# A change to a kernel

A Trainium2 kernel in raw Bass. Each change is traced through the code before it is run; then its result is given, and at the end why.

## The inputs

From the reference program:

~~~python
D_MODEL = 1024
BATCH = 1
SEQ = 1024
DEPTH = 2
GRID_W = 64
CTX_LEN = 256
N_MIXERS = 2
D_INNER = D_MODEL
HEAD_DIM = 64
N_HEADS = D_INNER // HEAD_DIM
N_FGROUPS = 8
FGROUP_DIM = D_INNER // N_FGROUPS
LORA_DECAY = 64
LORA_ICLR = 64
LORA_VRES = 32
N_DIR = 2
N_TSHIFT = 6
N_FOURIER = (DEPTH + 1) // 2
N_RWKV = DEPTH // 2
RMS_EPS = 1e-6
GN_EPS = 64e-5
kernel_name = "fnet_rwkv7_sandwich_adaln_prefix_trunk"
_drawn_inputs = setup_inputs
def setup_inputs(seed: int = 0) -> dict:
    key = jax.random.key(seed)
    ks = iter(jax.random.split(key, 40))
    nrm = lambda shape, s: jax.random.normal(next(ks), shape, jnp.float32) * s
    nv = max(N_RWKV - 1, 0)
    return {
        "x": nrm((BATCH, SEQ, D_MODEL), 1.0),
        "c": nrm((BATCH, D_MODEL), 1.0),
        "ctx": nrm((BATCH, CTX_LEN, D_MODEL), 1.0),
        "c_ctx": nrm((D_MODEL,), 1.0),
        "mod_w": nrm((DEPTH, D_MODEL, 3 * D_MODEL), D_MODEL ** -0.5),
        "mod_b": nrm((DEPTH, 3 * D_MODEL), 0.02),
        "norm_pre": 1.0 + nrm((DEPTH, D_MODEL), 0.05),
        "norm_post": 1.0 + nrm((DEPTH, D_MODEL), 0.05),
        "f_w_in": nrm((N_FOURIER, D_MODEL, 2 * D_INNER), D_MODEL ** -0.5),
        "f_w_mix": nrm((N_FOURIER, N_FGROUPS, FGROUP_DIM, FGROUP_DIM), FGROUP_DIM ** -0.5),
        "f_b_mix": nrm((N_FOURIER, D_INNER), 0.02),
        "f_w_out": nrm((N_FOURIER, D_INNER, D_MODEL), D_INNER ** -0.5),
        "r_mu": jax.random.uniform(next(ks), (N_RWKV, N_TSHIFT, D_MODEL), jnp.float32),
        "r_w_in": nrm((N_RWKV, 4, D_MODEL, D_INNER), D_MODEL ** -0.5),
        "r_w0": jax.random.uniform(next(ks), (N_RWKV, N_DIR, D_INNER), jnp.float32, minval=-3.0, maxval=0.5),
        "r_w1": nrm((N_RWKV, N_DIR, D_MODEL, LORA_DECAY), D_MODEL ** -0.5),
        "r_w2": nrm((N_RWKV, N_DIR, LORA_DECAY, D_INNER), 0.5 * LORA_DECAY ** -0.5),
        "r_a0": nrm((N_RWKV, N_DIR, D_INNER), 0.5),
        "r_a1": nrm((N_RWKV, N_DIR, D_MODEL, LORA_ICLR), D_MODEL ** -0.5),
        "r_a2": nrm((N_RWKV, N_DIR, LORA_ICLR, D_INNER), LORA_ICLR ** -0.5),
        "r_v0": nrm((nv, D_INNER), 0.5),
        "r_v1": nrm((nv, D_MODEL, LORA_VRES), D_MODEL ** -0.5),
        "r_v2": nrm((nv, LORA_VRES, D_INNER), LORA_VRES ** -0.5),
        "r_k_k": 1.0 + nrm((N_RWKV, D_INNER), 0.1),
        "r_k_a": 1.0 + nrm((N_RWKV, D_INNER), 0.1),
        "r_r_k": nrm((N_RWKV, N_HEADS, HEAD_DIM), 0.1),
        "r_ln_w": 1.0 + nrm((N_RWKV, D_INNER), 0.05),
        "r_ln_b": nrm((N_RWKV, D_INNER), 0.01),
        "r_w_out": nrm((N_RWKV, D_INNER, D_MODEL), D_INNER ** -0.5),
    }
def setup_inputs(seed=0):
    import zlib
    import numpy as np
    out = dict(_drawn_inputs(seed))
    spreads = {}
    factors = {'f_b_mix': 3.676, 'r_ln_w': 2.852, 'r_ln_b': 40.768}
    for name, (base, spread) in spreads.items():
        noise = np.random.default_rng([zlib.crc32(name.encode()), seed]).standard_normal(out[name].shape)
        drawn = base * np.exp(spread * noise) if base else spread * noise
        out[name] = __import__('jax').numpy.asarray(drawn.astype(out[name].dtype))
    for name, factor in factors.items():
        out[name] = (out[name] * factor).astype(out[name].dtype)
    return out
~~~

## The kernel

This version passes the check below. Parts that the changes do not touch are left out, as marked.

~~~python
from contextlib import ExitStack
import numpy as np
import concourse.bass as bass
from concourse import mybir
F32 = mybir.dt.float32
I32 = mybir.dt.int32
AX = mybir.AxisListType.X
ALU = mybir.AluOpType
ACT = mybir.ActivationFunctionType
P = 128
D = 1024
KT = D // P
# ... lines 13 to 15 left out
HD = 64
LORA = 64
NDIR = 2
CH = 128
NCH = T // CH
# ... lines 21 to 35 left out
def lat(a):
    return slice(CTX + a, CTX + LAT)
def build(nc, A):
    es = ExitStack()
    with es:
# ... lines 41 to 88 left out
        def mod_pre(v, l, c, done):
            v.scalar_tensor_tensor(pre_s[:, l, :, c], mod[:, l, KT:2 * KT, c], 1.0, vcol("norm_pre", l * KT, KT), ALU.add, ALU.mult).then_inc(done, 1)
        def mod_post(v, l, c, done):
            v.tensor_tensor(post_s[:, l, :, c], mod[:, l, 2 * KT:3 * KT, c], vcol("norm_post", l * KT, KT), ALU.mult).then_inc(done, 1)
        def post_diag(v, layer, c, diag, done):
            v.tensor_tensor(diag, ident[:].unsqueeze(1).broadcast_to([P, KT, P]),
                            post_s[:, layer, :, c].unsqueeze(2).broadcast_to([P, KT, P]), ALU.mult).then_inc(done, 1)
# ... lines 96 to 108 left out
        with ExitStack() as ph:
# ... lines 110 to 160 left out
            AFFINE = ((1, slice(0, CTX)), (0, slice(CTX, CTX + HALF)), (0, slice(CTX + HALF, T)))
            with nc.Block() as block:
# ... lines 163 to 281 left out
                def _(v):
                    v.memset(ps[:, 0, :], 0.0).then_inc(cleared, 1)
                    v.wait_ge(vec_in, 16)
                    v.tensor_scalar(kam[:], vcol("k_a", 0, KT), -1.0, 1.0, ALU.mult, ALU.add).then_inc(scaled, 1)
                    v.tensor_scalar(nkk[:], vcol("k_k", 0, KT), -1.0, None, ALU.mult).then_inc(scaled, 1)
                    v.wait_ge(cond_sig, 1)
                    v.tensor_tensor(cond[:].rearrange("p k c -> p c k"), vec[:, 0:2 * KT].rearrange("p (c k) -> p c k", c=2),
                                    sig[:].rearrange("p (c k) -> p c k", c=2), ALU.mult).then_inc(cond_ready, 1)
# ... lines 290 to 293 left out
                    for k in range(KT):
                        v.wait_ge(x_in[k], 16)
                        v.tensor_tensor(h0[:, k, :], xt[:, k, :], rstd[:], ALU.mult).then_inc(xn_ready, 1)
# ... lines 297 to 311 left out
                    for c, r in AFFINE:
                        for k in range(1, KT, 2):
                            v.tensor_scalar(h0[:, k, r], h0[:, k, r], pre_s[:, 0, k, c:c + 1], mod[:, 0, k, c:c + 1], ALU.mult, ALU.add).then_inc(h_dve, 1)
# ... lines 315 to 328 left out
                    def gated(g, i, a, n, z):
                        v.wait_ge(zs_out, g * 3 + i)
                        v.tensor_tensor(zb[:, 0, a:a + n], zsig[:, a:a + n], z, ALU.mult).then_inc(z_out, 1)
                    for g in range(KT):
# ... lines 333 to 378 left out
                        v.scalar_tensor_tensor(fgo[:, g, :], fb[:], vcol("f_b_mix", g), zb[:, 0, :], ALU.add, ALU.mult).then_inc(fg_out, 1)
# ... lines 380 to 498 left out
        with ExitStack() as ph:
# ... lines 500 to 517 left out
            cols = lambda t: slice(t * P, t * P + P)
            def shift_ctx(v, done, i):
# ... lines 520 to 529 left out
                v.scalar_tensor_tensor(fgo[:, :, a:b], nbc[:, :, a:b], 0.5, h[:, :, a:b], ALU.mult, ALU.subtract).then_inc(done, 1)
# ... lines 531 to 533 left out
            with nc.Block() as block:
# ... lines 535 to 668 left out
                def _(v):
                    def scaled(n):
# ... lines 671 to 675 left out
                        v.scalar_tensor_tensor(t1[n % 2][:], oband(n), rs[:, 0, n:n + 1], postb[:, cnd(ORDER[n])], ALU.mult, ALU.mult).then_inc(o_used, 1)
                    def diag(n):
# ... lines 678 to 682 left out
                        v.scalar_tensor_tensor(dg[n % 4][:], ident[:], rs[:, 1, n:n + 1], ident[:], ALU.mult, ALU.mult).then_inc(dg_ready, 1)
# ... lines 684 to 688 left out
                    def shift_right(t):
# ... lines 690 to 694 left out
                        v.scalar_tensor_tensor(fgo[:, :, cols(t)], n[:], 0.25, h, ALU.mult, ALU.subtract).then_inc(sh_done, 1)
# ... lines 696 to 699 left out
                    for n in range(NT):
# ... lines 701 to 722 left out
                        if n in (7, 8):
                            v.wait_ge(sh_done, 6)
                            for k in range(4 * (n - 7), 4 * (n - 7) + 4):
                                v.scalar_tensor_tensor(wmid[:, k, :], fgo[:, k, 512:1024], vcol("mu", 4 * KT + k), h1[:, k, 512:1024],
                                                       ALU.mult, ALU.add).then_inc(wmixed, 1)
# ... lines 728 to 734 left out
        with ExitStack() as ph:
# ... lines 736 to 743 left out
            sa = [unit(3 + 2 * u, 2).rearrange("p (d t) -> p d t", d=NDIR) for u in range(2)]
            ksum = fo[:, 2, 1, 0:LAT]
            sw, vo = [fo[:, 0], fo[:, 1]], sa
# ... lines 747 to 789 left out
            half = lambda h: slice(h * HD, (h + 1) * HD)
# ... lines 791 to 793 left out
            with nc.Block() as block:
# ... lines 795 to 906 left out
                def _(pe):
# ... lines 908 to 913 left out
                    def up(e, b):
# ... lines 915 to 923 left out
                        for d in range(NDIR):
                            r = slice(d * LORA, (d + 1) * LORA)
# ... lines 926 to 1028 left out
                def _(act):
                    def up_sigmoid(e, b):
# ... lines 1031 to 1041 left out
                        for d in range(NDIR):
                            act.activation((sw, sa)[m][j % 2][:, d, a:a + n], ps[:, 6 + d, 0:n], ACT.Sigmoid,
# ... lines 1044 to 1058 left out
                    def factor(j):
# ... lines 1060 to 1062 left out
                        for d in range(NDIR):
                            act.activation(fo[:, 0, d], sa[j % 2][:, d], ACT.Identity, scale=vcol("k_a", j), bias=kam[:, j:j + 1]).then_inc(am_ready, 1)
# ... lines 1065 to 1139 left out
                def _(g):
                    for j in range(KT):
                        g.wait_ge(k_out, j * 6 + 6)
                        g.wait_ge(am_ready, j * 2 + 2)
                        for d in range(NDIR):
                            g.tensor_tensor(fo[:, 0, d], kn[j % 2], fo[:, 0, d], ALU.mult).then_inc(kd_steps, 1)
# ... lines 1146 to 1165 left out
                def _(v):
                    def mix_in(mu_i, blks, after=None, need=None, out=xt):
                        for b, (a, n) in enumerate(blks):
# ... lines 1169 to 1171 left out
                            for k in range(KT):
                                v.scalar_tensor_tensor(out[:, k, o:o + n], dl[:, k, a:a + n], vcol("mu", mu_i * KT + k), h1[:, k, a:a + n],
                                                       ALU.mult, ALU.add).then_inc(mixed, 1)
                    def k_tile(j):
# ... lines 1176 to 1191 left out
                        for p_, i, o in banks:
                            count(v.scalar_tensor_tensor(o, i, nkk[:, j:j + 1], p_, ALU.mult, ALU.mult))
                        v.wait_ge(up_out, j * 6 + 6)
                        v.wait_ge(kk_steps, j * KK + 6)
                        for d in range(NDIR):
                            count(v.scalar_tensor_tensor(fo[:, 1, d], fo[:, 2, 0], -1.0, sa[j % 2][:, d], ALU.mult, ALU.mult))
# ... lines 1198 to 1204 left out
                    def rk_tile(i):
# ... lines 1206 to 1212 left out
                        v.scalar_tensor_tensor(four_c(rk), four_c(ro[q % 2][m]), vcol("r_k", RTILE(i)), ks[i % 2], ALU.mult, ALU.mult).then_inc(rkc, 1)
                    def bonus_out(i):
# ... lines 1215 to 1217 left out
                        v.tensor_tensor(four_c(bv), ps[:, 3:5, :].rearrange("p b (k t) -> p (b k) t", k=2), vn[i % 2], ALU.mult).then_inc(b_out, 1)
# ... lines 1219 to 1233 left out
                    def gate(q, o):
# ... lines 1235 to 1237 left out
                        v.tensor_tensor(c, gs[i], ps[:, BX[q % 2], :] if o == "21" else c, ALU.mult).then_inc(g_out, 1)
                    def mix_gate(lo, b, i):
                        v.wait_ge(p_mm, part_done(NPAIR - 1, i))
                        cols = slice(CTX + 512 * b, CTX + 512 * b + 512)
                        for k in range(lo, lo + 4):
                            v.scalar_tensor_tensor(xt[:, k, cols], dl[:, k, cols], vcol("mu", 3 * KT + k), h1[:, k, cols], ALU.mult, ALU.add).then_inc(mixed, 1)
# ... lines 1244 to 1319 left out
        NL, NH = LAT // P, KT * 2
# ... lines 1321 to 1326 left out
        every = lambda a: a.unsqueeze(2).broadcast_to([P, NH, HD])
        def load_tile(sp, n, y_in, b_in, g_in):
            tok = slice(ORDER[n] * P, ORDER[n] * P + P)
# ... lines 1330 to 1336 left out
        def centre(v, n):
            return v.scalar_tensor_tensor(heads(y[n % 2][:]), every(sm[n % 2][:]), -1.0 / HD, heads(y[n % 2][:]), ALU.mult, ALU.add)
# ... lines 1339 to 1346 left out
        def by_deviation(v, n):
            return v.tensor_tensor(heads(y[n % 2][:]), heads(y[n % 2][:]), every(sv[n % 2][:]), ALU.mult)
# ... lines 1349 to 1351 left out
        with ExitStack() as ph:
# ... lines 1353 to 1356 left out
            x1 = sb("x1", [P, NL, D])
# ... lines 1358 to 1367 left out
            with nc.Block() as block:
                @block.sync
                def _(sp):
                    sp.dma_start(x1[:], x1_d.rearrange("n p d -> p n d")).then_inc(x_in, 16)
# ... lines 1372 to 1376 left out
                    for n, t in enumerate(ORDER):
                        sp.wait_ge(res, n + 1)
                        sp.dma_start(A["out"][t], x1[:, t]).then_inc(st, 16)
# ... lines 1380 to 1446 left out
                def _(g):
                    post_diag(g, 1, 0, pd[:], pd_ready)
                    for n, t in enumerate(ORDER):
# ... lines 1450 to 1452 left out
                        g.tensor_tensor(x1[:, t], t1[n % 2][:], x1[:, t], ALU.add).then_inc(res, 1)
                @block.vector
                def _(v):
# ... lines 1456 to 1471 left out
                    def gate(n):
                        r = n % 2
                        for i in two:
                            half = slice(i * 4, i * 4 + 4)
# ... lines 1476 to 1478 left out
                            v.tensor_tensor(gl[r][:, half], gl[r][:, half], bi[r][:, half], ALU.add).then_inc(biased, 1)
                            v.wait_ge(biased, n * 2 + i + 1)
                            if n >= 2:
                                v.wait_ge(g_in[r], n // 2 * 16)
                            v.tensor_tensor(gl[r][:, half], gl[r][:, half], gi[r][:, half], ALU.mult).then_inc(gated, 1)
                    def out(n):
                        v.wait_ge(o_root, n + 1)
                        v.reciprocal(rs[:, n:n + 1], rs[:, n:n + 1]).then_inc(o_inv, 1)
                        v.wait_ge(o_inv, n + 1)
                        if n == 0:
                            v.wait_ge(pb_out, 2)
                        v.scalar_tensor_tensor(t1[n % 2][:], oband(n), rs[:, n:n + 1], pb[:], ALU.mult, ALU.mult).then_inc(o_used, 1)
                    means(1)
                    gate(0)
                    norm(1)
                    for n in range(NL + 1):
                        if n:
                            out(n - 1)
                        if n + 1 < NL:
                            gate(n + 1)
                        if n + 2 < NL:
                            means(n + 2)
                            norm(n + 2)
CK = 64
LEVELS = (2, 4, 8, 16, 32)
NMASK = 256 + 128 * len(LEVELS)
SETS = 5
REG = {"r": 0, "st": 128, "sa": 256}
PA = {"g0": 1, "g1": 2, "t2": 3, "m2": 4, "t4": 5}
# ... lines 1508 to 1514 stand in the diff
       "dve_first": [len(DA)] * NCH, "dve_second": [len(DB)] * NCH, "two": [2] * NCH,
       "operands": [4, 4] + [5] * (NCH - 2), "rmask": LAT_ONLY(2), "y": LAT_ONLY(2),
       "state": [2] * (NCH - 1) + [1]}
def count(per, j, cc, i):
    n = PER[per]
    full, rest = divmod(cc, NCH)
    return j * sum(n) + (full * sum(n) + sum(n[:rest]) + i)
def mirror(cc):
    c = cc % NCH
    return cc - c + (1 - c if c < 2 else NCH + 1 - c)
def scan(nc, es, sem, ps, A, fe_d, v_d, y_d, w_last, first, ones, gate_st):
    load_tile, both_ways, head_sums, centre, squares, square_sums, deviation, inverse, by_deviation = first
    ph = es.enter_context(ExitStack())
    def sb(name, shape, dt=F32):
        return ph.enter_context(nc.sbuf_tensor(name, shape, dt))
    two = range(2)
    B4 = 2 * NDIR
    own = lambda h: slice(h * HD, (h + 1) * HD)
    other = lambda h: own(1 - h)
    tab = sb("scan_tab", [P, 576])
    ident, restart = tab[:, 0:64], tab[:, 448:576]
    xmask = [tab[:, 64 + d * 192:256 + d * 192] for d in range(NDIR)]
    maskf = sb("mask_in", [P, NMASK])
    mask = sb("mask", [P, NMASK], I32)
    F = [sb(f"feat{s}", [P, 1792]) for s in two]
    cum = [sb(f"cum{s}", [P, B4, CK]) for s in two]
    E1 = [sb(f"decay{l}", [P, 272]) for l in range(SETS)]
    E3 = [sb(f"growth{s}", [P, B4, CK]) for s in two]
    bk = [sb(f"bk{s}", [P, B4, 2, CK]) for s in two]
    ar, NG, XG = ([sb(f"{n}{l}", [P, B4, 3, CK]) for l in range(SETS)] for n in ("ar", "NG", "XG"))
# ... lines 1545 to 1563 left out
    cum_ready, exp_ready, op_ready, sp_ready = sem("cum_ready"), sem("exp_ready"), sem("operands_ready"), sem("sp_ready")
    pa, pb, pr, psa, pst, py = (sem(n) for n in ("pe_first", "pe_second", "pe_r", "pe_sa", "pe_state", "pe_y"))
# ... lines 1566 to 1568 left out
    is_lat = lambda cc: cc % NCH >= 2
    par = lambda cc: cc % 2
    lng = lambda cc: cc % SETS
    trd = lambda j, cc: (j * NCH + cc) % 3
    flat = lambda t: t.rearrange("p b t -> p (b t)")
    d4 = lambda a: a.rearrange("p (d b) t -> p d b t", d=2)
# ... lines 1575 to 1577 left out
    def chunk_done(eng, j, cc):
        if is_lat(cc):
# ... lines 1580 to 1602 left out
    def decays(cc, rows, lo, ds):
        return E1[lng(cc)][rows, lo:lo + 2 * ds].rearrange("p (d x) -> p d x", d=2)
    def before(cc, rows):
        return decays(cc, rows, 0, 134)[:, :, 0:132].rearrange("p d (b y) -> p d b y", y=66)[:, :, :, 0:CK]
    def upto(cc, rows):
        return decays(cc, rows, 1, 132)[:, :, 0:132].rearrange("p d (b y) -> p d b y", y=66)[:, :, :, 0:CK]
    def pend(cc, rows):
        return decays(cc, rows, 64, 69)[:, :, 0:67:66]
    def pend_turn(c, rows, sub):
        lo, step = (64, 135) if sub == 0 else (130, 3)
        return E1[lng(c)][rows, lo:lo + step + 1:step]
    with nc.Block() as block:
        @block.sync
        def _(sp):
            sp.dma_start(tab[:], A["stab"]).then_inc(tab_in, 16)
            def load_f(j, cc):
                s = par(cc)
                ge(sp, op_ready, count("operands", j, cc - 1, 0))
                sp.dma_start(F[s][:, 0:512], fe_d[j * NCH + cc, :, 0:4].rearrange("p f t -> p (f t)")).then_inc(ld_f[s], 16)
                sp.dma_start(F[s][:, 640:1152], fe_d[j * NCH + mirror(cc), :, 3:7].rearrange("p f t -> p (f t)")).then_inc(ld_f[s], 16)
                if is_lat(cc):
                    sp.dma_start(F[s][:, 512:640], fe_d[j * NCH + cc, :, 7]).then_inc(ld_f[s], 16)
                    sp.dma_start(F[s][:, 1152:1280], fe_d[j * NCH + mirror(cc), :, 7]).then_inc(ld_f[s], 16)
            def load_v(j, cc):
                l = lng(cc)
# ... lines 1628 to 1632 left out
            def store_y(j, c):
                s = par(c)
# ... lines 1635 to 1639 left out
            def period(j, c, ahead):
                if c + 4 >= 0 and (ahead or c + 4 < NCH):
# ... lines 1642 to 1644 left out
                if c + 3 >= 0 and (ahead or c + 3 < NCH):
                    load_v(j, c + 3)
                if c >= 0 and is_lat(c):
# ... lines 1648 to 1650 left out
            for j in range(KT):
                for c in range(0 if j else -4, NCH):
                    period(j, c, j < KT - 1)
                    if j == KT - 1 and c == NCH - 3:
                        sp.wait_ge(y_st[0], KT * 256 - 64)
                        sp.wait_ge(y_st[1], KT * 256 - 128)
                        for u in two:
                            sp.wait_ge(gate_st[u], KT // 4 * 64)
                        load_tile(sp, 0, y0_in, y0_in, y0_in)
                        load_tile(sp, 1, y1_in, y1_in, y1_in)
            sp.wait_ge(wl_in, KT * 16)
            sp.wait_ge(y1_in, 48)
            for s in two:
                sp.wait_ge(y_st[s], KT * 4 * 64)
        @block.gpsimd
        def _(g):
            for l in range(SETS):
                g.memset(E1[l][:], 1.0).then_inc(decay_ones, 1)
            g.wait_ge(tab_in, 16)
            def state_scaled(j, c, sub):
                l = lng(c)
                g.wait_ge(dst, count("two", j, c, sub) + 1)
                g.tensor_tensor(SP[:], S[sub][:], pend_turn(c, slice(0, P), sub).unsqueeze(2).broadcast_to([P, NDIR, CK]), ALU.mult).then_inc(sp_ready, 1)
            def operands(j, cc):
                s, l = par(cc), lng(cc)
                every = slice(0, P)
                fe = lambda rows, lo, x: F[s][rows, lo:lo + 2 * x].rearrange("p (d x) -> p d x", d=2)[:, :, 0:P].rearrange("p d (b t) -> p d b t", b=2)
                g.wait_ge(exp_ready, count("two", j, cc, 2))
                ge(g, pa, count("first", j, cc - 2, PA["g1"]))
# ... lines 1680 to 1697 stand in the diff
        @block.scalar
        def _(act):
            act.activation(warm[:], ones[:, 0:1], ACT.Exp)
            act.wait_ge(decay_ones, SETS)
            act.wait_ge(tab_in, 16)
            def identities(s):
                for e in [MT1[s]] + [TT[k][s] for k in LEVELS]:
                    act.activation(e[:], ident.unsqueeze(1).broadcast_to([P, B4, CK]), ACT.Copy).then_inc(msk, 1)
            identities(0)
            def exps(j, cc):
                s, l = par(cc), lng(cc)
                act.wait_ge(cum_ready, count("two", j, cc, 2))
                chunk_done(act, j, cc - SETS)
                act.activation(E1[l][:, 0:264].rearrange("p (b y) -> p b y", y=66)[:, :, 1:CK + 1], cum[s][:], ACT.Exp, scale=-DECAY).then_inc(exp_ready, 1)
                ge(act, op_ready, count("operands", j, cc - 2, 2))
                act.activation(E3[s][:], cum[s][:], ACT.Exp, scale=DECAY).then_inc(exp_ready, 1)
            def first_n(j, cc, d):
                act.wait_ge(pa, count("first", j, cc, PA[f"g{d}"]))
                act.activation(gout(NG[lng(cc)], d, 0, 2), gall(0, 0, 2), ACT.Copy).then_inc(aa, 1)
            def first_m2(j, cc):
                act.wait_ge(pa, count("first", j, cc, PA["m2"]))
                act.activation(changed(M_cols[par(cc)], 2), changed(ps[:, 4, :], 2), ACT.Copy).then_inc(aa, 1)
            def second(j, cc, name):
                act.wait_ge(pb, count("second", j, cc, PB["mt32" if name == "xt" else name]))
                if name == "xt":
                    act.activation(x_cols(MT[trd(j, cc)]), x_cols(lev(5)), ACT.Copy).then_inc(ab, 1)
                else:
                    k = int(name[1:])
                    act.activation(changed(M_cols[par(cc)], k), changed(ps[:, 5, :], k), ACT.Copy).then_inc(ab, 1)
            def r(j, c, sub):
                act.wait_ge(pr, count("two", j, c, sub + 1))
                act.activation(Rs[sub][:], chain(sub, "r"), ACT.Copy).then_inc(ard, 1)
            def sa(j, c, sub):
                act.wait_ge(psa, count("two", j, c, sub + 1))
                act.activation(SA[sub][:], chain(sub, "sa"), ACT.Copy).then_inc(asa, 1)
            def y(j, c, sub):
                if sub == 0:
                    ge(act, y_st[par(c)], j * 256 + (c - 2) // 2 * 64)
                act.wait_ge(py, count("y", j, c, sub + 1))
# ... lines 1737 to 1766 stand in the diff
                    y(j, c, 1)
                if B_:
                    second(j, c + 1, "xt")
            for j in range(KT):
                for c in range(0 if j else -3, NCH):
                    period(j, c, j < KT - 1)
            act.wait_ge(y0_centred, 1)
            squares(act, 0).then_inc(y0_sq, 1)
            act.wait_ge(y0_sq_sum, 1)
            deviation(act, 0).then_inc(y0_root, 1)
        @block.vector
        def _(v):
            v.wait_ge(tab_in, 16)
            v.memset(S[0][:], 0.0).then_inc(dst, 1)
            def masks():
                v.wait_ge(mask_in, 16)
                v.tensor_copy(mask[:], maskf[:]).then_inc(mask_ready, 1)
                v.wait_ge(mask_ready, 1)
                v.wait_ge(msk, 2 * 6)
            def masked(k, cc, bank):
                lo = 256 + LEVELS.index(k) * 128
                return v.copy_predicated(changed(TT_cols[k][par(cc)], k), runs(mask[:, lo:lo + 128], k), changed(ps[:, bank, :], k))
            def cums(j, cc):
                s = par(cc)
                v.wait_ge(ld_f[s], j * 288 + (cc // NCH * 288 + 32 + cc % NCH // 2 * 64))
                ge(v, exp_ready, count("two", j, cc - 2, 2))
                v.tensor_tensor_scan(flat(cum[s][:, 0:2]), restart, F[s][:, 256:384], 0.0, ALU.mult, ALU.add).then_inc(cum_ready, 1)
                v.tensor_tensor_scan(flat(cum[s][:, 2:4])[:, ::-1], restart, F[s][:, 1024:1152][:, ::-1], 0.0, ALU.mult, ALU.add).then_inc(cum_ready, 1)
            def first_mt1(j, cc):
                s = par(cc)
                v.wait_ge(aa, count("act_first", j, cc, AA["n1"]))
                v.copy_predicated(MT1[s][:], mask[:, 0:256].rearrange("p (b t) -> p b t", b=B4), NG[lng(cc)][:, :, 0, :]).then_inc(da, 1)
            def first_m1(j, cc):
                s = par(cc)
                v.wait_ge(da, count("dve_first", j, cc, DA["mt1"]))
                v.transpose(flat(M[s]), flat(MT1[s][:])).then_inc(da, 1)
            def first_x(j, cc, d):
                n = 3 if is_lat(cc) else 2
                v.wait_ge(pa, count("first", j, cc, PA[f"g{d}"]))
                v.tensor_tensor(gout(XG[lng(cc)], d, 0, n), gall(1, 0, n), xmask[d][:, 0:n * CK].unsqueeze(1).broadcast_to([P, 2, n * CK]), ALU.mult).then_inc(da, 1)
            def first_r(j, cc, d):
                v.wait_ge(aa, count("act_first", j, cc, AA[f"n{d}"]))
                v.tensor_tensor(gout(NG[lng(cc)], d, 2, 3), gall(0, 2, 3), xmask[d][:, 128:192].unsqueeze(1).broadcast_to([P, 2, CK]), ALU.mult).then_inc(drm, 1)
            def first_t(j, cc, k):
                v.wait_ge(pa, count("first", j, cc, PA[f"t{k}"]))
                masked(k, cc, 4).then_inc(da, 1)
            def first_mt2(j, cc):
                v.wait_ge(aa, count("act_first", j, cc, AA["m2"]))
                v.transpose(flat(MT[trd(j, cc)][:]), flat(M[par(cc)])).then_inc(da, 1)
            def second_t(j, cc, k):
                v.wait_ge(pb, count("second", j, cc, PB[f"t{k}"]))
                masked(k, cc, 5).then_inc(db, 1)
            def second_mt(j, cc, k):
                v.wait_ge(ab, count("act_second", j, cc, AB[f"m{k}"]))
                v.transpose(flat(MT[trd(j, cc)][:]), flat(M[par(cc)])).then_inc(db, 1)
            def state(j, c, sub):
                if c == NCH - 1 and sub == 1:
                    v.wait_ge(psa, count("two", j, c, 2))
                    v.memset(S[0][:], 0.0).then_inc(dst, 1)
                    return
                v.wait_ge(sp_ready, count("state", j, c, sub + 1))
                v.wait_ge(pst, count("state", j, c, sub + 1))
                v.tensor_tensor(S[1 - sub][:], chain(sub, "st"), SP[:], ALU.add).then_inc(dst, 1)
            def period(j, c, ahead):
                A_, B_, Q_ = c + 2 >= 0 and (ahead or c + 2 < NCH), c + 1 >= 0 and (ahead or c + 1 < NCH), c >= 0
                if ahead or c + 3 < NCH:
# ... lines 1833 to 1869 stand in the diff
                    period(j, c, j < KT - 1)
            v.wait_ge(y0_in, 48)
            both_ways(v, 0).then_inc(y0_sum, 1)
            v.wait_ge(y0_sum, 1)
            head_sums(v, 0).then_inc(y0_means, 1)
            v.wait_ge(y0_means, 1)
            centre(v, 0).then_inc(y0_centred, 1)
            v.wait_ge(y0_sq, 1)
            square_sums(v, 0).then_inc(y0_sq_sum, 1)
            v.wait_ge(y0_root, 1)
            inverse(v, 0).then_inc(y0_inv, 1)
            v.wait_ge(y0_inv, 1)
            by_deviation(v, 0).then_inc(y0_normed, 1)
            v.wait_ge(y0_normed, 1)
        @block.tensor
        def _(pe):
            pairs = [(d, h) for d in range(NDIR) for h in two]
            def products(j, cc, d):
                s, l = par(cc), lng(cc)
                n = 3 if is_lat(cc) else 2
                if d == 0:
                    pe.wait_ge(op_ready, count("operands", j, cc + 1, 0))
                    ge(pe, aa, count("act_first", j, cc - 1, AA["n1"]))
                    ge(pe, da, count("dve_first", j, cc - 1, DA["x1"]))
                    ge(pe, drm, count("rmask", j, cc, 0))
                else:
                    pe.wait_ge(aa, count("act_first", j, cc, AA["n0"]))
                    pe.wait_ge(da, count("dve_first", j, cc, DA["x0"]))
                    ge(pe, drm, count("rmask", j, cc, 1 if is_lat(cc) else 0))
                for b in two:
                    i = 2 * d + b
                    for h in two:
                        o = own(h)
                        pe.matmul(gp(o, 0, b, n), bk[s][o, i, h, :], ar[l][o, i, 0:n, :], start=True, stop=True)
                    for h in two:
                        o = own(h)
                        mm = pe.matmul(gp(other(h), 1, b, n), bk[s][o, i, 1 - h, :], ar[l][o, i, 0:n, :], start=True, stop=True)
                mm.then_inc(pa, 1)
# ... lines 1908 to 1913 left out
            def t2(j, cc):
                s = par(cc)
                pe.wait_ge(da, count("dve_first", j, cc, DA["m1"]))
                ge(pe, da, count("dve_first", j, cc - 1, DA["t4"]))
                level(lev(4), NG[lng(cc)][:, :, 0, :], M[s], pa)
            def m2(j, cc):
                s = par(cc)
                pe.wait_ge(da, count("dve_first", j, cc, DA["t2"]))
                level(lev(4), MT1[s], TT[2][s], pa)
            def t4(j, cc):
                s = par(cc)
                pe.wait_ge(aa, count("act_first", j, cc, AA["m2"]))
                level(lev(4), NG[lng(cc)][:, :, 0, :], M[s], pa)
            def m4(j, cc):
                s = par(cc)
                pe.wait_ge(da, count("dve_first", j, cc, DA["t4"]))
                ge(pe, ab, count("act_second", j, cc - 1, AB["xt"]))
                level(lev(5), MT[trd(j, cc)], TT[4][s], pb)
            def t(j, cc, k):
                s = par(cc)
                pe.wait_ge(ab, count("act_second", j, cc, AB[f"m{k // 2}"]))
                level(lev(5), NG[lng(cc)][:, :, 0, :], M[s], pb)
            def m(j, cc, k):
                s = par(cc)
                pe.wait_ge(db, count("dve_second", j, cc, DB[f"t{k}"]))
                level(lev(5), MT[trd(j, cc)], TT[k][s], pb)
            def mt32(j, cc):
                s = par(cc)
# ... lines 1942 to 1949 left out
            def v_of_a(j, nx, d):
                c, sub = nx
                i = at(sub, d)
                for h in two:
                    pe.matmul(chain(sub, "r")[own(h), d, :], XG[lng(c)][other(h), i, 0, :], V[lng(c)][other(h), i, :], start=d == 0, stop=False, skip_group_check=True)
            def v_of_k(j, nx, d):
                c, sub = nx
                i = at(sub, d)
                for h in two:
                    mm = pe.matmul(chain(sub, "st")[own(h), d, :], XG[lng(c)][other(h), i, 1, :], V[lng(c)][other(h), i, :], start=False, stop=False, skip_group_check=True)
                return mm
            def v_of_r(j, nx, d):
                c, sub = nx
                i = at(sub, d)
                for h in two:
                    pe.matmul(ybank(sub)[own(h), d, :], XG[lng(c)][other(h), i, 2, :], V[lng(c)][other(h), i, :], start=d == 0, stop=False, skip_group_check=True)
            def v_ready(j, cc):
                pe.wait_ge(ld_v[lng(cc)], j * 128 + (cc // NCH * 128 + 64 + cc % NCH // SETS * 64))
                pe.wait_ge(da, count("dve_first", j, cc, DA["x1"]))
# ... lines 1969 to 1977 left out
            def a_state(j, c, sub):
# ... lines 1979 to 1984 left out
                for d in range(NDIR):
                    for h in two:
                        o = own(h)
                        mm = pe.matmul(chain(sub, "r")[o, d, :], ar[lng(c)][o, at(sub, d), 0, :], S[sub][o, d, :], start=False, stop=True, skip_group_check=True)
# ... lines 1989 to 1991 left out
            def r_state(j, c, sub):
                nx = following(j, c, sub)
                for d in range(NDIR):
                    if is_lat(c):
                        for h in two:
                            o = own(h)
                            pe.matmul(ybank(sub)[o, d, :], ar[lng(c)][o, at(sub, d), 2, :], S[sub][o, d, :], start=False, stop=False, skip_group_check=True)
                    if nx and has_state(nx):
                        v_of_k(j, nx, d)
            def sa(j, c, sub):
                nx = following(j, c, sub)
                pe.wait_ge(ard, count("two", j, c, sub + 1))
                if sub == 0:
                    pe.wait_ge(ab, count("act_second", j, c, AB["xt"]))
                ride = nx and is_lat(nx[0])
                if ride:
                    last = nx[0] - 1
                    ge(pe, ay, count("y", j, last, nx[1] + 1 if is_lat(last) else 0))
                for d in range(NDIR):
                    for h in two:
                        o = own(h)
                        mm = pe.matmul(chain(sub, "sa")[o, d, :], MT[trd(j, c)][o, at(sub, d), :], Rs[sub][o, d, :], start=False, stop=True, skip_group_check=True)
                    if ride:
                        v_of_r(j, nx, d)
                mm.then_inc(psa, 1)
            def b_state(j, c, sub):
                pe.wait_ge(asa, count("two", j, c, sub + 1))
                if not has_state((c, sub)):
                    return
                for d, h in pairs:
                    o = own(h)
                    mm = pe.matmul(chain(sub, "st")[o, d, :], NG[lng(c)][o, at(sub, d), 1, :], SA[sub][o, d, :], start=False, stop=True, skip_group_check=True)
                mm.then_inc(pst, 1)
            def y(j, c, sub):
                if sub == 0:
                    pe.wait_ge(drm, count("rmask", j, c, 2))
                for d, h in pairs:
                    o = own(h)
                    mm = pe.matmul(ybank(sub)[o, d, :], NG[lng(c)][o, at(sub, d), 2, :], SA[sub][o, d, :], start=False, stop=True, skip_group_check=True)
                mm.then_inc(py, 1)
            def period(j, c, ahead):
                A_, B_, Q_ = c + 2 >= 0 and (ahead or c + 2 < NCH), c + 1 >= 0 and (ahead or c + 1 < NCH), c >= 0
                a, b = c + 2, c + 1
# ... lines 2035 to 2057 stand in the diff
                if B_:
                    t(j, b, 16)
                if Q_:
                    sa(j, c, 1)
                if A_:
                    t2(j, a)
                if B_:
# ... lines 2065 to 2076 stand in the diff
                    mt32(j, b)
                if j == 0 and c == -1:
                    v_alone(j, (0, 0))
            pe.wait_ge(tab_in, 16)
            for j in range(KT):
                for c in range(0 if j else -2, NCH):
                    period(j, c, j < KT - 1)
    ph.close()
def kernel(x, c, ctx, c_ctx, mod_w, mod_b, norm_pre, norm_post, f_w_in, f_w_mix, f_b_mix, f_w_out,
           r_mu, r_w_in, r_w0, r_w1, r_w2, r_a0, r_a1, r_a2, r_v0, r_v1, r_v2,
           r_k_k, r_k_a, r_r_k, r_ln_w, r_ln_b, r_w_out):
    import concourse.bacc as bacc
    from concourse.bass_utils import run_bass_kernel_spmd
    n = lambda a: np.asarray(a)
    cols = lambda a: n(a).reshape(-1, P).T
    slabs = lambda w, e: np.ascontiguousarray(n(w).reshape(KT, P, e, P).transpose(2, 1, 0, 3))
    rows_of = lambda w: np.ascontiguousarray(w.reshape(KT, P, D).transpose(1, 0, 2))
    vec = np.ascontiguousarray(np.concatenate([cols(a) for a in (
        c, c_ctx, n(mod_b)[0], n(mod_b)[1], norm_pre, norm_post, f_b_mix, r_mu, r_w0, r_a0, r_k_k, r_k_a, r_r_k, r_ln_w, r_ln_b)], axis=1))
    ang = lambda a, b, m: 2 * np.pi * ((np.outer(np.arange(a), np.arange(b)) % m) / m)
    cg = ang(P, P, P)
    ctab = np.stack([np.cos(cg), np.sin(cg)], axis=1) / np.sqrt(P)
    QUART = HALF // 2
    tg = ang(QUART, HALF + 1, LAT)
    ct, st = np.cos(tg) / np.sqrt(LAT), np.sin(tg) / np.sqrt(LAT)
    st[0] = np.sin(np.pi * np.arange(HALF + 1) / 2) / np.sqrt(LAT)
    both = lambda a, b: np.stack([a, b], axis=1).reshape(2, P, 2, -1).transpose(1, 0, 2, 3)
    teven, todd = both(ct[:, 0::2], np.sin(tg[:, 0::2]) / np.sqrt(LAT)), both(ct[:, 1::2], st[:, 1::2])
    xg = ang(P, CTX, CTX)
    tctx = np.stack([np.cos(xg), -np.sin(xg)], axis=1) / np.sqrt(CTX)
# ... lines 2107 to 2143 left out
~~~

## The check

Each version is built for the chip and then run in the instruction-level simulator with its race detector on. The run must end, and the outputs must be finite and agree with the reference within bounds. A version can fail by a data race, a semaphore race, a deadlock, NaN or inf, wrong values, a read of memory that it has not written, or a refusal by the build. The simulator fills memory that was never written with NaN and refuses most reads of bytes that still belong to an earlier tile.

## Change 1, to the kernel above

~~~diff
--- before.py
+++ after.py
@@ -1508,7 +1508,7 @@
 PB = {"m4": 1, "t8": 2, "m8": 3, "t16": 4, "m16": 5, "t32": 6, "mt32": 7}
 AA = {"n0": 1, "n1": 2, "m2": 3}
 AB = {"m4": 1, "m8": 2, "m16": 3, "xt": 4}
-DA = {"x0": 1, "x1": 2, "mt1": 3, "m1": 4, "t2": 5, "mt2": 6, "t4": 7}
+DA = {"x0": 1, "mt1": 2, "m1": 3, "t2": 4, "x1": 5, "mt2": 6, "t4": 7}
 DB = {"mt4": 1, "t8": 2, "mt8": 3, "t16": 4, "mt16": 5, "t32": 6}
 LAT_ONLY = lambda n: [0, 0] + [n] * (NCH - 2)
 PER = {"first": [len(PA)] * NCH, "second": [len(PB)] * NCH, "act_first": [len(AA)] * NCH, "act_second": [len(AB)] * NCH,
@@ -1680,18 +1680,24 @@
                 for slot, lo in ((0, 128), (1, 0)):
                     g.tensor_tensor(d4(bk[s][:, :, slot, :]), fe(every, lo, 768), d4(E3[s][:]), ALU.mult).then_inc(op_ready, 1)
                 chunk_done(g, j, cc - SETS)
-                g.tensor_tensor(d4(ar[l][:, :, 0, :]), fe(every, 384, 256), before(cc, every), ALU.mult).then_inc(op_ready, 1)
+                if is_lat(cc):
+                    g.tensor_tensor(d4(ar[l][:, :, 2, :]), fe(every, 512, 640), upto(cc, every), ALU.mult).then_inc(op_ready, 1)
                 g.tensor_tensor(d4(ar[l][:, :, 1, :]), d4(ident.unsqueeze(1).broadcast_to([P, B4, CK])),
                                 pend(cc, every).unsqueeze(3).broadcast_to([P, 2, 2, CK]), ALU.mult).then_inc(op_ready, 1)
-                if is_lat(cc):
-                    g.tensor_tensor(d4(ar[l][:, :, 2, :]), fe(every, 512, 640), upto(cc, every), ALU.mult).then_inc(op_ready, 1)
+            def last_operand(j, cc):
+                s, l = par(cc), lng(cc)
+                every = slice(0, P)
+                g.tensor_tensor(d4(ar[l][:, :, 0, :]), F[s][:, 384:896].rearrange("p (d x) -> p d x", d=2)[:, :, 0:P].rearrange("p d (b t) -> p d b t", b=2), before(cc, every), ALU.mult).then_inc(op_ready, 1)
             def period(j, c, ahead):
+                coming = ahead or c + 3 < NCH
                 if c >= 0:
                     state_scaled(j, c, 0)
-                    if c < NCH - 1:
-                        state_scaled(j, c, 1)
-                if ahead or c + 3 < NCH:
+                if coming:
                     operands(j, c + 3)
+                if 0 <= c < NCH - 1:
+                    state_scaled(j, c, 1)
+                if coming:
+                    last_operand(j, c + 3)
             for j in range(KT):
                 for c in range(0 if j else -3, NCH):
                     period(j, c, j < KT - 1)
@@ -1737,30 +1743,29 @@
                 act.activation(turn(sub, Y[par(c)]), ybank(sub), ACT.Copy).then_inc(ay, 1)
             def period(j, c, ahead):
                 A_, B_, Q_ = c + 2 >= 0 and (ahead or c + 2 < NCH), c + 1 >= 0 and (ahead or c + 1 < NCH), c >= 0
+                if Q_:
+                    r(j, c, 0)
+                if A_:
+                    first_n(j, c + 2, 0)
                 if B_:
                     second(j, c + 1, "m4")
                 if Q_:
-                    r(j, c, 0)
+                    sa(j, c, 0)
                 if ahead or c + 3 < NCH:
                     exps(j, c + 3)
                 if j == 0 and c == -2:
                     identities(1)
                 if A_:
-                    first_n(j, c + 2, 0)
-                if Q_:
-                    sa(j, c, 0)
+                    first_n(j, c + 2, 1)
                 if B_:
                     second(j, c + 1, "m8")
-                if A_:
-                    first_n(j, c + 2, 1)
                 if Q_ and is_lat(c):
                     y(j, c, 0)
                 if Q_:
                     r(j, c, 1)
+                    sa(j, c, 1)
                 if B_:
                     second(j, c + 1, "m16")
-                if Q_:
-                    sa(j, c, 1)
                 if A_:
                     first_m2(j, c + 2)
                 if Q_ and is_lat(c):
@@ -1833,37 +1838,34 @@
                     cums(j, c + 3)
                 if j == 0 and c == -2:
                     masks()
+                if A_:
+                    first_x(j, c + 2, 0)
+                if A_ and is_lat(c + 2):
+                    first_r(j, c + 2, 0)
                 if B_:
                     second_mt(j, c + 1, 4)
-                if A_:
-                    first_x(j, c + 2, 0)
-                    if is_lat(c + 2):
-                        first_r(j, c + 2, 0)
-                if B_:
                     second_t(j, c + 1, 8)
                 if Q_:
                     state(j, c, 0)
-                if B_:
-                    second_mt(j, c + 1, 8)
                 if A_:
-                    first_x(j, c + 2, 1)
                     first_mt1(j, c + 2)
                     first_m1(j, c + 2)
                 if B_:
+                    second_mt(j, c + 1, 8)
                     second_t(j, c + 1, 16)
                 if A_:
-                    if is_lat(c + 2):
-                        first_r(j, c + 2, 1)
                     first_t(j, c + 2, 2)
+                    first_x(j, c + 2, 1)
+                if B_:
+                    second_mt(j, c + 1, 16)
+                if A_ and is_lat(c + 2):
+                    first_r(j, c + 2, 1)
                 if Q_:
                     state(j, c, 1)
                 if B_:
-                    second_mt(j, c + 1, 16)
+                    second_t(j, c + 1, 32)
                 if A_:
                     first_mt2(j, c + 2)
-                if B_:
-                    second_t(j, c + 1, 32)
-                if A_:
                     first_t(j, c + 2, 4)
             for j in range(KT):
                 for c in range(0 if j else -3, NCH):
@@ -2035,23 +2037,23 @@
                 lat = Q_ and is_lat(c)
                 if Q_:
                     a_state(j, c, 0)
-                    r_state(j, c, 0)
+                if A_:
+                    products(j, a, 0)
                 if B_:
                     m4(j, b)
-                if A_:
-                    products(j, a, 0)
                 if Q_:
+                    r_state(j, c, 0)
                     sa(j, c, 0)
                 if B_:
                     t(j, b, 8)
+                if A_:
+                    products(j, a, 1)
                 if Q_:
                     b_state(j, c, 0)
+                if B_:
+                    m(j, b, 8)
                 if lat:
                     y(j, c, 0)
-                if B_:
-                    m(j, b, 8)
-                if A_:
-                    products(j, a, 1)
                 if Q_:
                     a_state(j, c, 1)
                     r_state(j, c, 1)
@@ -2065,12 +2067,12 @@
                     m(j, b, 16)
                 if Q_:
                     b_state(j, c, 1)
-                if lat:
-                    y(j, c, 1)
                 if A_:
                     m2(j, a)
                 if B_:
                     t(j, b, 32)
+                if lat:
+                    y(j, c, 1)
                 if A_:
                     t4(j, a)
                 if B_:
~~~

### Trace

**Step 1. Hunks in order.**
- `DA`: x1 moves from 2 to 5; mt1, m1, t2 become 2, 3, 4; mt2 and t4 stay 6 and 7. Semaphore `da`.
- gpsimd: `ar` slots are written in the order 2, 1, 0. Slot 0 goes into `last_operand`, issued after `state_scaled(j, c, 1)`, which itself moves behind `operands`. Touches `ar`, `F`, `E1`, `SP`, `op_ready`, `sp_ready`.
- scalar: `r`, `first_n` and `sa` are issued earlier, `exps` later; `sa(c,1)` precedes `m16`.
- vector: `first_x(…,1)` goes behind `first_t(…,2)`; the `second_*` calls and `first_r` are shuffled.
- tensor, first hunk: `products(a,0)` goes ahead of `m4`, `r_state(c,0)` behind it, `products(a,1)` ahead of `b_state(c,0)`, `y(c,0)` behind `m(b,8)`.
- tensor, second hunk: `y(c,1)` goes behind `t(b,32)`.

**Step 2. Do the `DA` numbers match the issue order?** The vector queue now issues x0, mt1, m1, t2, x1, mt2, t4 for chunk c+2, giving 1 to 7. The other tables:
- DB: mt4, t8, mt8, t16, mt16, t32, unchanged.
- AA: n0, n1, m2, unchanged.
- AB: m4, m8, m16, xt, unchanged.
- PA: g0, g1, t2, m2, t4, unchanged.
- PB: m4, t8, m8, t16, m16, t32, mt32, unchanged.

All the printed waits go by name.

**Step 3. Did anything rely on m1 implying x1?** `t2` waits for m1 (now 3) and reads only `NG` slot 0 and `M`. `NG` is covered because `first_mt1` waited for `aa` n1. The readers of `XG` go through `v_ready`, which names x1 (now 5). The next overwrite of the product banks, `products(j,cc+1,0)`, also waits for x1 by name, for n1, and for both `drm` increments. x1 for chunk c+1 is issued in vector period c-1, before tensor period c needs it.

**Step 4. Operand counts.** A context chunk gives bk, bk, ar1, ar0 = 4; a latent one bk, bk, ar2, ar1, ar0 = 5. `PER["operands"]` agrees. The only partial wait, in `exps`, is `count("operands", j, cc - 2, 2)`, and the first two increments are still the `E3` readers. `load_f` and `products` wait for whole chunks, so `last_operand` is included. Its view is `F[s][:, 384:896]` split in 256s, giving 384:512 and 640:768, the same bytes as `fe(every, 384, 256)`. It follows `chunk_done(g, j, cc - SETS)` on the same queue.

**Step 5. `SP` and `S`.** `state_scaled(c,1)` waits for `dst` at count+1, which means `state(c,0)` has finished and so has read `SP`. At c = 9 sub 1 is skipped by `0 <= c < NCH - 1`, and `PER["state"]` has 1 there. `state(c,1)` overwrites `S[0]` after `pst` from `b_state(c,1)`. The moved `r_state(c,0)`, which reads `S[0]`, is still earlier on the tensor queue, and the Trainium skill's TensorE page says matmuls start and complete in program order. For the `S[0]` memset at c = 9 the wait is `psa` of `sa(c,1)`, again behind `r_state(c,0)`.

**Step 6. `E1` reuse.** `exps(c+3)` overwrites the set of chunk c-2, which `state_scaled(c-2,1)` read later than before. Is that read ordered? `a_state(c-1,0)`'s waits are in lines left out, so the proof rests on other lines: `state(c-2,1)` waits for that `sp_ready`. In vector order `cums(c+3)` follows it, and `exps` waits for `cum_ready`. Ordered.

**Step 7. PSUM.** The old order already put `products`, `m4`, `t` and `m` between `v_of_r`, `r_state` and `y`. Since `first_mm` clears written bits over a bank, the Y accumulators cannot share a bank with those without having failed before, so the new interleaving adds no clearing. The order inside the chain (`a_state`, `r_state`, `sa`, `b_state`) is unchanged. Moving `y(c,1)` past `m2` and `t32` leaves it after `r_state(c,1)` and before `sa(c+1,0)`, whose ride into `ybank(1)` waits for `ay` of (c,1). `sa(c,1)` rides into `ybank(0)` after `ay` of (c,0).
- Bank 5 alternates: `m(k)` waits for `db` t(k), `t(k)` for `ab` m(k/2).
- Bank 4: `m2` waits for t2 = 4, `t4` for `aa` m2.
- Product banks: `products(…,1)` waits for n0, x0 and the first `first_r`, all issued earlier on their queues.

**Step 8. SBUF reuse by late readers.** `SA[1]` is read by the later `y(c,1)`; its next writer, scalar `sa(c+1,1)`, waits for a `psa` issued after it. `NG` slot 2 of chunk c-3 is rewritten by `first_r(c+2)` only after tensor period c products. `MT` has three slots: `first_mt2(c+2)` reuses c-1's, whose last `sa(c-1,1)` lies a period back. `M[par]` of chunk c is last used in period c-1, and `first_m1(c+2)` sits behind g1 of c+2.

**Step 9. Deadlock, start.** At c = -3, `cums(0)`, `exps(0)`, `operands(0)` and `last_operand(0)` give `op_ready` 4. At c = -2 the vector queue does `cums(1)` and then `masks()`, blocking on `msk` 12. The scalar queue now has `first_n(0,0)` before `exps(1)` and `identities(1)`. Is that a cycle? `first_n(0,0)` needs g0 of chunk 0, and `products(0,0,0)` needs only `op_ready` 4; its `ge` counts on earlier chunks are not positive. `exps(1)` needs `cums(1)`, issued before `masks()`. No cycle.

**Step 10. Deadlock, middle trip c = 4.**
- `a_state(4,0)`, `products(6,0)`, `m4(5)` need only period 3 results.
- Scalar `r`, n0, m4 follow, then `sa(4,0)` after tensor `sa`; `exps(7)` has `cums(7)`.
- Vector x0, `first_r`, mt4, t8 follow from n0, m4 and t8. `products(6,1)` and `b_state(4,0)` pass, then `state(4,0)`.
- gpsimd: `operands(7)` needs `exps(7)`, which does not need `state(4,1)`; `state_scaled(4,1)` then needs `state(4,0)`. Fine.
- n1 frees mt1 and m1; m8 frees mt8; t16 follows `a_state(4,1)`; `sa(4,1)` frees t2, then x1.
- Scalar `sa(4,1)` precedes m16; `b_state(4,1)` frees `state(4,1)`; m2, t32, `y(4,1)`, t4 and mt32 follow in order.

**Step 11. Last trip.** At j = 7, c = 9 `coming`, `A_` and `B_` are false; both state steps run, with the memset as the last. `load_f` needs whole-chunk counts from an earlier gpsimd period, so it closes no loop. The bodies of `chunk_done`, `a_state` and `mt32` are left out; their calls keep their order relative to what they guard.

**Step 12. Weighing.** No fault was found. The riskiest new access is the delayed `first_x(…,1)` read of product PSUM and write of `XG`, closed by `ge(pe, da, count("dve_first", j, cc - 1, DA["x1"]))` and the same name in `v_ready`. The forecast is a pass, with some doubt left for the bodies not printed.

Verdict before the run: it passes the check (chance of passing: 90 in 100).

### Result

The version passed the check. It also gave the right result on a Trainium2 chip.

## Why change 1 passed

A near version deadlocked:

~~~text
DeadlockException: Deadlock detected!
simulate(): machine quiescent with 57 timeline(s) still parked — deadlock:
  core 0 I-13088: parked on SemWait { wait: SyncWait { sync_type: semaphore, id: 143, ant_name: Some("dve_first"), wait_mode: sem_ge_imm, wait_value: Some(4), wait_reg: None }, receive_overhead_ns: 29 }
  core 0 I-5421: parked on SemWait { wait: SyncWait { sync_type: semaphore, id: 127, ant_name: Some("operands_ready"), wait_mode: sem_ge_imm, wait_value: Some(13), wait_reg: None }, receive_overhead_ns: 0 }
[cut]
~~~

From that version to this one:

~~~diff
--- before.py
+++ after.py
@@ -1509,5 +1509,5 @@
 AA = {"n0": 1, "n1": 2, "m2": 3}
 AB = {"m4": 1, "m8": 2, "m16": 3, "xt": 4}
-DA = {"x0": 1, "x1": 2, "mt1": 3, "m1": 4, "t2": 5, "mt2": 6, "t4": 7}
+DA = {"x0": 1, "mt1": 2, "m1": 3, "t2": 4, "x1": 5, "mt2": 6, "t4": 7}
 DB = {"mt4": 1, "t8": 2, "mt8": 3, "t16": 4, "mt16": 5, "t32": 6}
 LAT_ONLY = lambda n: [0, 0] + [n] * (NCH - 2)
~~~

The tightest place is the seven-count numbering of `da`. The vector queue now issues x0, mt1, m1, t2, x1, mt2, t4, and each increments `da` by one. Waits look their value up by name, so the table must list the same order: `DA = {"x0": 1, "mt1": 2, "m1": 3, "t2": 4, "x1": 5, "mt2": 6, "t4": 7}`. That rule comes from the code.

The near version kept mt1 = 3 and m1 = 4 with the new order. For chunk 0, `first_m1` waits on `DA["mt1"]`, value 3, when x0 and mt1 have given 2. The third increment is its own. The vector queue stops there. Tensor `t2` waits on `DA["m1"]`, value 4; this is likely the parked `dve_first` wait of I-13088.

The `operands_ready` 13 is likely `load_f(0, 4)`, since `count("operands", 0, 3, 0)` is 4 + 4 + 5 = 13. `cums(0, 2)` is never reached, so `op_ready` stays at 8. The message does not name the instructions.

Late x1 stays safe through `count("dve_first", j, cc - 1, DA["x1"])` in `products` and `DA["x1"]` in `v_ready`. In the kernel before the change, x1 was issued second and the old table agreed.

The trace in hindsight. Steps 2 and 3 decided it: they matched the issue order 1 to 7 to the table, and followed each reader of x1. Step 2 did not spell out that `first_m1` would block its own queue under the old table, but it checked exactly the agreement that the near version lacks. Step 7 rests partly on a guess: the bank layout of Y is not printed, and it argues from the earlier version having passed. Steps 8 to 11 lean on bodies left out (`chunk_done`, `a_state`, `mt32`), which step 11 admits in part. The pass settles those doubts for the simulated run; the chip gave the right result as well.

To carry over. When instructions that increment one semaphore are reordered and waits look up positions in a table, recount the new issue order against the table, including waits on the incrementing queue itself, and then recheck every reader of the instruction that moved later.
